# A change to a kernel

A Trainium2 kernel in raw Bass. Each change is traced through the code before it is run; then its result is given, and at the end why.

## The inputs

From the reference program:

~~~python
D_MODEL = 1024
BATCH = 1
SEQ = 512
DEPTH = 1
CHUNK = 64
D_MIX = D_MODEL
S5_WIDTH = 512
S5_GROUP = 16
S5_GROUPS = S5_WIDTH // S5_GROUP
S5_STATE = 64
S5_DT_MIN = 1e-3
S5_DT_MAX = 1e-1
MLA_WIDTH = D_MIX - S5_WIDTH
MLA_HEADS = 8
MLA_NOPE = 64
MLA_ROPE = 32
MLA_V = MLA_WIDTH // MLA_HEADS
Q_LORA = 384
KV_LORA = 256
ROPE_THETA = 10000.0
Q_BLOCK = 128
D_IN = S5_WIDTH + Q_LORA + KV_LORA + MLA_ROPE
PEER_HEADS = 8
PEER_NKEYS = 128
PEER_EXPERTS = PEER_NKEYS * PEER_NKEYS
PEER_QDIM = 256
PEER_HALF = PEER_QDIM // 2
PEER_TOPK = 16
PEER_BLOCK = 128
DEEPNORM_ALPHA = (2.0 * DEPTH) ** 0.25
DEEPNORM_BETA = (8.0 * DEPTH) ** -0.25
NORM_EPS = 1e-6
MASK_VALUE = -1e30
kernel_name = "hybrid_s5_mla_peer_block"
~~~

The reference program's inputs, by name, type and shape:

~~~text
x: float32 [1, 512, 1024]
c: float32 [1, 1024]
positions: int32 [1, 512]
w_ada: float32 [1, 1024, 6144]
b_ada: float32 [1, 6144]
w_in: float32 [1, 1024, 1184]
s5_lambda_re: float32 [1, 32, 64]
s5_lambda_im: float32 [1, 32, 64]
s5_log_dt: float32 [1, 32]
s5_b_re: float32 [1, 32, 64, 16]
s5_b_im: float32 [1, 32, 64, 16]
s5_c_re: float32 [1, 32, 16, 64]
s5_c_im: float32 [1, 32, 16, 64]
s5_d: float32 [1, 512]
s5_w_glu: float32 [1, 512, 512]
s5_b_glu: float32 [1, 512]
mla_q_norm: float32 [1, 384]
mla_w_uq: float32 [1, 384, 768]
mla_kv_norm: float32 [1, 256]
mla_w_ukv: float32 [1, 256, 1024]
gn_s5: float32 [1, 512]
gn_mla: float32 [1, 512]
w_out: float32 [1, 1024, 1024]
ln1_g: float32 [1, 1024]
ln1_b: float32 [1, 1024]
peer_w_query: float32 [1, 1024, 2048]
peer_keys1: float32 [1, 8, 128, 128]
peer_keys2: float32 [1, 8, 128, 128]
peer_u: float32 [1, 16384, 1024]
peer_v: float32 [1, 16384, 1024]
ln2_g: float32 [1, 1024]
ln2_b: float32 [1, 1024]
~~~

## The kernel

This version passes the check below. Parts that the changes do not touch are left out, as marked.

~~~python
import numpy as np
import concourse.bass as bass
from concourse import mybir
F32 = mybir.dt.float32
F32R = mybir.dt.float32r
U32 = mybir.dt.uint32
F16 = mybir.dt.float16
BF16 = mybir.dt.bfloat16
I32 = mybir.dt.int32
ACT = mybir.ActivationFunctionType
ALU = mybir.AluOpType
AXX = mybir.AxisListType.X
P = 128
KB = 1024
T = 512
# ... lines 16 to 18 left out
S5W, GROUPS, GH, NS = 512, 32, 16, 64
SK = S5W // P
NQ = GROUPS // 2
CH = 8
NC = T // CH
QL, KVL, ROPE, NOPE, HEADS, VD = 384, 256, 32, 64, 8, 64
QK, KK = QL // P, KVL // P
D_IN = S5W + QL + KVL + ROPE
NMOD = 6 * D // P
PH, PKEYS, PTOP, PHALF = 8, 128, 16, 128
ALPHA = 2.0 ** 0.25
EPS = 1e-6
SCALE = float(NOPE + ROPE) ** -0.5
# ... lines 32 to 41 left out
for _name, _m in ROWS:
    ROW_AT[_name] = _n
# ... lines 44 to 49 stand in the diff
        self.u_scr = nc.dram_tensor("u_scr", (S5W, T), F32).ap()
# ... lines 51 to 58 left out
    def sb(self, name, shape, at, dtype=F32):
        return self.nc.alloc_sbuf_tensor_at(name, shape, dtype, offset=self.base + int(round(at * KB)))
    def sem(self, name):
        return self.nc.alloc_semaphore(name)
    def sems(self, names):
        return [self.sem(n) for n in names.split()]
class Steps:
    def __init__(self, sem):
        self.eng, self.sem, self.n = None, sem, 0
# ... lines 68 to 74 left out
    def tell(self, ins, sem, n=1, by=1):
        ins.then_inc(sem, by)
        self.eng.wait_ge(sem, n)
def place(k):
    k.ident = k.sb("ident", [P, P], 0)
    k.ones = k.sb("ones", [P, P], 0.5)
    k.cols = k.sb("cols", [P, NROWS + NQ], 1)
# ... lines 82 to 84 left out
    k.eps = k.sb("eps", [P, 3], 1.84375)
# ... lines 86 to 90 left out
    k.w_ada = k.sb("w_ada", [P, 3, DK, 512], 75)
    k.uT = k.sb("uT", [P, SK, CH, NC], 123)
    k.cqT = k.sb("cqT", [P, QK, T], 131)
    k.ckvT = k.sb("ckvT", [P, KK, T], 137)
    k.krT = k.sb("krT", [P, 2, T], 141)
    k.rcos = k.sb("rcos", [P, T], 145)
    k.rsin = k.sb("rsin", [P, T], 147)
# ... lines 98 to 106 left out
    k.zr = k.sb("zr", [P, NQ, CH + 1, GH], 157)
    k.zn = k.sb("zn", [P, NQ, CH + 1, GH], 166)
# ... lines 109 to 117 left out
    k.turn_c = k.sb("turn_c", [P, TURNS, NQ], 195.125)
    k.turn_x = k.sb("turn_x", [P, TURNS, NQ], 195.5)
# ... lines 120 to 126 stand in the diff
    k.s_cols, k.s_s5in, k.s_crep, k.s_ropein, k.s_ident, k.s_tab = k.sems("s_cols s_s5in s_crep s_ropein s_ident s_tab")
# ... lines 128 to 133 stand in the diff
    k.z_ready, k.dt_ready, k.lrd_ready, k.mag_ready, k.rep_ready = k.sems("z_ready dt_ready lrd_ready mag_ready rep_ready")
    k.red_ready, k.sin_ready, k.rope_red, k.rope_sin, k.bb_ready = k.sems("red_ready sin_ready rope_red rope_sin bb_ready")
    k.s_wuq, k.s_wukv, k.s_lncol = k.sems("s_wuq s_wukv s_lncol")
    w_ada = io["w_ada"][0].rearrange("(kt p) n -> p kt n", p=P)
    w_in = io["w_in"][0].rearrange("(kt p) n -> p kt n", p=P)
    PART = [0, 2, 1, 3] + list(range(4, 12))
    @k.block.sync
    def _(sp):
# ... lines 142 to 148 stand in the diff
            sp.dma_start(k.w_in[:, 2 * two:2 * two + 2, :], w_in[:, 2 * two:2 * two + 2, :]).then_inc(k.s_win[two], 16)
# ... lines 150 to 166 left out
        for kt in range(QK):
            sp.dma_start(k.w_qn[:, kt], w_uq[:, kt, :, 0:NOPE]).then_inc(k.s_wuq, 16)
        sp.wait_ge(k.mod_acc_ready, 3)
        for kt in range(KK):
# ... lines 171 to 181 left out
    def _(act):
# ... lines 183 to 219 left out
        act.wait_ge(k.pow_done, 1)
        act.wait_ge(k.xchain_done, 1)
# ... lines 222 to 229 stand in the diff
            if i == 0:
                nc.scalar.activation(dst, ps[0:ROPE, bank, :], ACT.Copy).then_inc(k.kr_ready, 1)
# ... lines 232 to 237 stand in the diff
                    nc.scalar.activation(k.krT[:, j, :], ps[:, 4 + j, :], ACT.Copy)
    @k.block.gpsimd
    def _(pool):
# ... lines 241 to 252 left out
        hr = ROPE // 2
        for r in range(4):
            at = r * ROPE
            nc.gpsimd.tensor_copy(k.rep[:, 0, at:at + ROPE], k.ident[0:ROPE, 0:ROPE])
# ... lines 257 to 262 stand in the diff
        ai = k.api[:, 0, :].unsqueeze(2).broadcast_to([P, NQ, GH])
        for j in range(CH - 2, -1, -1):
# ... lines 265 to 275 left out
    def _(dve):
        step = k.dve_steps.on(dve)
        v = nc.vector
        tt = v.tensor_tensor
# ... lines 280 to 327 left out
        for dst, x1, x2, y1, y2, op in (("cr", sv["nr"], sv["lre"], aim, sv["lim"], ALU.add),
                                        ("ci", aim, sv["lre"], sv["nr"], sv["lim"], ALU.subtract)):
# ... lines 330 to 336 left out
        for dst, m1, m2, op in ((k.xr, cr, ci, ALU.subtract), (k.xi, ci, cr, ALU.add)):
# ... lines 338 to 377 left out
    def _(pe):
        mm = nc.tensor.matmul
        def modulation_row(i):
            pe.wait_ge(wa[i % 3], 16 * (i // 3 + 1))
# ... lines 382 to 387 stand in the diff
            ins.then_inc(k.mod_mm, 1)
        def modulation_columns(i):
# ... lines 390 to 392 left out
            for m in range(4):
                at = 4 * PART[i] + m
                ins = mm(ps[:, 7, at:at + 1], k.modp[:, i % 2, m * P:(m + 1) * P], k.ones[:, 0:1], start=True, stop=True)
            ins.then_inc(k.mod_cols, 1)
        def first_tiles(kt):
            pe.wait_ge(k.ht_ready, kt + 1)
            pe.wait_ge(k.s_win[kt // 2], 16)
# ... lines 400 to 407 stand in the diff
        modulation_columns(1)
# ... lines 409 to 416 left out
        for kt in range(4, DK):
# ... lines 418 to 421 left out
        for i, (_, cols, bank) in enumerate(LATER):
# ... lines 423 to 432 left out
            if i == 2:
# ... lines 434 to 436 left out
                for j in range(2):
                    ins = mm(ps[:, 4 + j, :], k.rep[:, j, :], k.kr32[:, :], start=True, stop=True)
                ins.then_inc(k.seq_out, 1)
# ... lines 440 to 457 stand in the diff
    k.rkv = k.sb("rkv", [P, T], 121)
    k.mag = k.sb("mag", [P, NQ, NC + 1], 195.5)
    k.brow = k.sb("brow", [P, 2, 512], 38)
    k.modrow = k.sb("modrow", [P, 2, 512], 42)
# ... lines 462 to 468 stand in the diff
    k.probT = k.sb("probT", [P, 2, TT, P], 86)
# ... lines 470 to 474 left out
NOPE_AT = (slice(0, NOPE), slice(NOPE, P))
# ... lines 476 to 491 stand in the diff
                         bass.AP(b_ada.tensor, b_ada.offset + (4 + g) * 512, [[0, 32], [4 * 512, 2], [1, 512]])).then_inc(k.s_brow, 16)
        sp.dma_start(u_scr.rearrange("(m p) t -> p m t", p=P),
                     k.uT[:, :, :, :].rearrange("p m s c -> p m (s c)")).then_inc(k.s_uout, 16)
# ... lines 495 to 504 left out
        for r in range(4):
            sp.dma_start(k.kh[MASK_AT[r], r::4, :],
                         bass.AP(mask.tensor, mask.offset + ROPE * T, [[T, ROPE], [0, 2], [1, T]])).then_inc(k.s_mask, 16)
# ... lines 508 to 513 stand in the diff
        pool.wait_ge(k.bpad_zero, 1)
        for part, x in enumerate((k.xr, k.xi)):
            for g2 in range(2):
                half = slice(g2 * NS, (g2 + 1) * NS)
# ... lines 518 to 529 stand in the diff
        n = 0
        def evac(pairs, n):
            act.wait_ge(k.a2_out, n + 1)
# ... lines 533 to 550 stand in the diff
            n += 1
# ... lines 552 to 555 left out
    def _(dve):
        step = k.dve_steps.on(dve)
        v = nc.vector
# ... lines 559 to 572 stand in the diff
            c0, s0, c1, s1 = tc[:, :, 0:n], ts[:, :, 0:n], tc[:, :, n:2 * n], ts[:, :, n:2 * n]
            t0, t1 = k.sct[:, 0, :, 0:n], k.sct[:, 1, :, 0:n]
            tt(c1, c0, c, ALU.mult)
            tt(t0, s0, s, ALU.mult)
            tt(s1, s0, c, ALU.mult)
# ... lines 578 to 586 stand in the diff
        ins.then_inc(k.cqn_ready, 1)
        dve.wait_ge(k.mod_tail, 1)
        dve.wait_ge(k.s_brow, 64)
# ... lines 590 to 625 stand in the diff
        tt(t0, br, ts, ALU.mult)
# ... lines 627 to 631 left out
        for part, b in enumerate((k.ir, k.ii)):
# ... lines 633 to 651 stand in the diff
                    pe.wait_ge(k.a2_evac, n - 3)
                for q in range(4):
                    ins = nc.tensor.transpose(ps[:, n % 4, q * P:(q + 1) * P],
# ... lines 655 to 675 stand in the diff
                ins = mm(ps[:, n % 4], k.w_qn[:, kt, 2 * i:2 * i + 2].rearrange("p h c -> p (h c)"), k.cqn[:, kt],
# ... lines 677 to 688 stand in the diff
                ins = mm(ps[:, 4 + b, (q % 4) * P:(q % 4 + 1) * P], (k.xtr, k.xti)[part][:, q],
# ... lines 690 to 710 stand in the diff
            pe.wait_ge(k.a2_evac, n - 3)
# ... lines 712 to 716 left out
        for i in range(TT):
            pe.wait_ge(k.a2_evac, n - 3)
            for kt in range(KK):
                ins = mm(ps[:, n % 4], k.ckvn[:, kt, i * P:(i + 1) * P], k.w_v[:, kt].rearrange("p h c -> p (h c)"),
# ... lines 721 to 726 stand in the diff
    mm = nc.tensor.matmul
    jobs = [(qb, h) for qb in range(TT) for h in range(HEADS)]
    TURN_AT = {2 + 2 * j: j for j in range(5)}
    SB = (0, 1, 2, 7)
    @k.block.tensor
    def _(pe):
        def scores(i):
            qb, h = jobs[i]
# ... lines 735 to 746 stand in the diff
            ins.then_inc(k.pt_out, 1)
        def values(i):
            qb, h = jobs[i]
# ... lines 750 to 752 left out
            for kb in range(qb + 1):
                ins = mm(ps[:, 5 + qb % 2, h * VD:(h + 1) * VD], k.probT[:, i % 2, kb], k.v[:, kb, h, :],
# ... lines 755 to 760 stand in the diff
            if 2 <= i < len(jobs) + 2:
# ... lines 762 to 765 left out
    def _(act):
# ... lines 767 to 790 left out
        for part, x in enumerate((k.ir, k.ii)):
# ... lines 792 to 796 left out
    def _(dve):
        v = nc.vector
        tt = v.tensor_tensor
        def turn_back(n):
            zr, zi, wr, wi = k.ir[:, :, 1:], k.ii[:, :, 1:], k.sct[:, 0, :, 1:], k.sct[:, 1, :, 1:]
            tc, ts = k.turn[:, 0], k.turn[:, 1]
# ... lines 803 to 809 left out
            elif n == 3:
                tt(wi, wi, tc, ALU.mult)
                dve.wait_ge(k.turned, 3)
                tt(zr, zr, wr, ALU.subtract).then_inc(k.turned, 1)
            elif n == 4:
# ... lines 815 to 820 stand in the diff
            dve.wait_ge(k.pv_out, HEADS * (qb + 1))
            tt(k.y_mla[:, qb].rearrange("p (h c) -> p h c", c=VD), ps[:, 5 + qb % 2].rearrange("p (h c) -> p h c", c=VD),
               k.rinv[:, qb * HEADS:(qb + 1) * HEADS].unsqueeze(2).broadcast_to([P, HEADS, VD]), ALU.mult).then_inc(k.o_evac, 1)
        for i, (qb, h) in enumerate(jobs):
# ... lines 825 to 828 left out
# ... lines 829 to 850 stand in the diff
    k.sq5 = k.sb("sq5", [P, SK, T], 14)
# ... lines 852 to 875 left out
XB = [(5, 6), (7, 0), (1, 2), (3, 0)]
# ... lines 877 to 879 left out
def mix(nc, io, k, ps):
# ... lines 881 to 891 left out
    mm = nc.tensor.matmul
# ... lines 893 to 912 left out
        for name, dst in (("ln1_g", k.ln_g), ("ln1_b", k.ln_b)):
            a = io[name]
            sp.dma_start(dst[:, :], bass.AP(a.tensor, a.offset, [[0, P], [1, D]])).then_inc(k.s_ln1, 16)
        for dst, row in ((k.shift_row, k.mod_scr[0, 2:4]), (k.h_row, k.mod_scr[1, 0:2])):
# ... lines 917 to 929 left out
        step = k.pool_steps.on(pool)
        tt = nc.gpsimd.tensor_tensor
# ... lines 932 to 934 left out
        for kt in range(SK):
# ... lines 936 to 1016 left out
        step = k.dve_steps.on(dve)
        v = nc.vector
        tt = v.tensor_tensor
# ... lines 1020 to 1028 left out
        for kt in range(SK):
# ... lines 1030 to 1072 left out
    def _(pe):
# ... lines 1074 to 1093 left out
        def turn(t):
            pe.wait_ge(k.xn_ready, t + 1)
            for half in range(2):
                for j in range(4):
                    kt = 4 * half + j
# ... lines 1099 to 1105 stand in the diff
        state_outputs(1)
# ... lines 1107 to 1148 left out
TD = T - SP
DT = TD // P
CHK = 32
HOTS = 4
BATCH = 16
GROUPS4 = TD // HOTS
# ... lines 1155 to 1160 stand in the diff
    k.iota = k.sb("iota", [P, PKEYS], 3)
# ... lines 1162 to 1177 left out
    k.utl = [k.sb(f"utl{i}", [P, DK, P], at, F32R) for i, at in enumerate((62, 66, 106))]
# ... lines 1179 to 1186 stand in the diff
    k.tops = k.sb("tops", [P, 2, PH, PTOP], 88)
    k.topc = k.sb("topc", [P, 2, PH, PTOP], 89, U32)
    k.cabf = k.sb("cabf", [P, 2, PH * PTOP], 90)
# ... lines 1190 to 1200 left out
    k.stage = k.sb("stage", [P, 2, PKEYS, CHK], 110)
# ... lines 1202 to 1219 left out
def query(nc, io, k, ps):
# ... lines 1221 to 1223 left out
    mm = nc.tensor.matmul
# ... lines 1225 to 1269 left out
        for half in range(2):
# ... lines 1271 to 1294 left out
    def _(act):
# ... lines 1296 to 1300 left out
        for n, (kind, g, i, b) in enumerate(k.items):
            act.wait_ge(k.q_out, n + 1)
            if kind == "q":
                dst = k.qT[:, g % 2, i]
            else:
                dst = k.s_all[:, i, 2 * g:2 * g + 2].rearrange("p a b c -> p (a b c)")
# ... lines 1307 to 1309 left out
            if kind == "q" and g == PAIRS - 1 and i >= 2:
                act.wait_ge(k.s_u[i - 2], 16)
                nc.scalar.activation(k.uth[i - 2][:, :, :], k.u_raw[:, i - 2], ACT.Copy).then_inc(k.uth_done, 1)
# ... lines 1313 to 1324 stand in the diff
    return steps
def experts(nc, io, k, ps, out):
# ... lines 1327 to 1341 left out
    mm = nc.tensor.matmul
    NCH = TD // CHK
    PER_CH = CHK // HOTS
    PER_BATCH = BATCH // HOTS
# ... lines 1346 to 1353 left out
        for half in range(2):
# ... lines 1355 to 1434 left out
        for half in range(2):
# ... lines 1436 to 1441 left out
        tt = nc.gpsimd.tensor_tensor
# ... lines 1443 to 1469 left out
    def _(act):
# ... lines 1471 to 1495 left out
        def evacuate_g(n):
            ch, at = n // PER_CH, n % PER_CH * HOTS
# ... lines 1498 to 1507 left out
        def split_w_high(n):
            act.wait_ge(k.w_done, n + 1)
# ... lines 1510 to 1516 stand in the diff
        copy(y_sp, k.h_row[:, :]).then_inc(k.h_sp, 1)
# ... lines 1518 to 1614 left out
    def _(dve):
        v = nc.vector
        tt = v.tensor_tensor
        step = k.dve_steps.on(dve)
        done = {"rows": 0}
# ... lines 1620 to 1625 stand in the diff
# ... lines 1626 to 1639 left out
            ins.then_inc(k.row_used, 1)
# ... lines 1641 to 1647 stand in the diff
            vals = {(h, d): k.vals[:, it % 2, 2 * j + h, d] for h, d in lists}
            idx = {(h, d): k.idx[:, it % 2, 2 * j + h, d] for h, d in lists}
            dve.wait_ge(k.q_evac, k.item_at["s", j, it])
            for x in lists:
                ins = v.max(vals[x][:, 0:8], s[x])
            step(ins)
            for x in lists:
                v.max_index(idx[x][:, 0:8], vals[x][:, 0:8], s[x])
            for h, d in lists:
                ins = v.match_replace(k.s2[:, h, d], vals[h, d][:, 0:8], s[h, d], BIG_NEG)
            step(ins)
            for h, d in lists:
                ins = v.max(vals[h, d][:, 8:16], k.s2[:, h, d])
# ... lines 1661 to 1671 stand in the diff
                ins = v.max(tops[h][:, 0:8], cands[h])
            step(ins)
            for h in two:
                v.max_index(topc[h][:, 0:8], tops[h][:, 0:8], cands[h])
            for h in two:
                ins = v.match_replace(k.cand2[:, h], tops[h][:, 0:8], cands[h], BIG_NEG)
            step(ins)
            for h in two:
                ins = v.max(tops[h][:, 8:16], k.cand2[:, h])
            step(ins)
            for h in two:
                ins = v.max_index(topc[h][:, 8:16], tops[h][:, 8:16], k.cand2[:, h])
            step(ins)
        def routing(it, rows):
            tops = k.tops[:, it % 2]
            step(v.tensor_copy(best, tops[:, :, 0]))
            tt(tops, tops, best.unsqueeze(2).broadcast_to([P, PH, PTOP]), ALU.subtract).then_inc(k.exp6_in, 1)
# ... lines 1689 to 1696 stand in the diff
                v.tensor_copy(idxf, k.idx[:, it % 2, :, side, :])
                step(tt(e3, k.cabf[:, side].unsqueeze(2).broadcast_to([P, PH * PTOP, PTOP]),
                        iota16.unsqueeze(1).broadcast_to([P, PH * PTOP, PTOP]), ALU.is_equal))
                step(tt(e4, e4, idxf.unsqueeze(2).broadcast_to([P, PH, PTOP, PTOP]), ALU.mult))
                ins = v.tensor_reduce(k.route[:, it, side], e3, AXX, ALU.add)
                if side == 0 or it == 0:
                    step(ins)
                if side == 0:
                    use_rows(rows[1])
                elif it:
                    ins.then_inc(k.route_ready, 1)
            if it == 0:
                v.scalar_tensor_tensor(k.row_at[:, :], k.route[:, 0, 0], float(PKEYS), k.route[:, 0, 1],
                                       ALU.mult, ALU.add).then_inc(k.rows_at, 1)
            dve.wait_ge(k.exp6_done, it + 1)
            step(v.tensor_reduce(gsum, tops, AXX, ALU.add))
            step(v.reciprocal(gsum, gsum))
            gate = k.route[:, it, 2] if it else k.gate_sp[:, :]
            ins = tt(gate.rearrange("p (h c) -> p h c", h=PH), tops,
                     gsum.unsqueeze(2).broadcast_to([P, PH, PTOP]), ALU.mult)
            if it:
                ins.then_inc(k.route_ready, 1)
                dve.wait_ge(k.route_ready, 2 * it)
            else:
                step(ins)
# ... lines 1722 to 1756 left out
        def normal(t):
            dve.wait_ge(k.ln_sq, TT + t + 1)
            step(v.reciprocal(k.rstd2[:, t:t + 1], k.rstd2[:, t:t + 1]))
# ... lines 1760 to 1776 stand in the diff
            routing(it, rows[4:])
        v.tensor_copy(k.iota_b[:, :, :], k.iota[:, :].unsqueeze(1).broadcast_to([P, BATCH, PKEYS]))
        dve.wait_ge(k.rt_evac, 1)
        for t in range(DT):
            at = slice(t * P, (t + 1) * P)
# ... lines 1782 to 1817 left out
        for half in range(2):
# ... lines 1819 to 1821 left out
def build(nc, io, out):
# ... lines 1823 to 1825 left out
# ... lines 1826 to 1832 stand in the diff
                part()
# ... lines 1834 to 1836 left out
def rope_rows():
    inv = np.float32(10000.0) ** (-np.arange(0, ROPE, 2, dtype=np.float32) / np.float32(ROPE))
    sign = np.repeat(np.array([-1.0, 1.0], np.float32), ROPE // 2)
    first = np.repeat(np.array([1.0, 0.0], np.float32), P // 2)
    return np.stack([np.tile(inv, 8), np.tile(sign, 4), first, np.ones(P, np.float32)], 1).astype(np.float32)
def by_column(inputs):
    cols = [np.asarray(inputs[name]).reshape(-1, P).T for name, _ in ROWS]
    cols.append(np.repeat(np.asarray(inputs["s5_log_dt"]).reshape(NQ, 2).T, NS, axis=0))
    return np.ascontiguousarray(np.concatenate(cols, axis=1))
# ... lines 1846 to 1849 left out
    rows = np.zeros((2, ROPE, T), np.float32)
# ... lines 1851 to 1859 left out
def kernel(**inputs):
# ... lines 1861 to 1864 left out
    for name in _INS + ["b_ada", "rope_rows", "mask_rows", "xT", "cols", "s5_b", "s5_c", "keysT", "ln_cols"]:
# ... lines 1866 to 1881 left out
        elif name == "peer_u":
# ... lines 1883 to 1885 left out
            io["peer_uT"] = nc.dram_tensor("in_peer_uT", blocks.shape, F32, kind="ExternalInput").ap()
# ... lines 1887 to 1889 left out
        io[name] = nc.dram_tensor("in_" + name, a.shape, mybir.dt.from_np(a.dtype), kind="ExternalInput").ap()
# ... lines 1891 to 1893 left out
~~~

## The check

Each version is built for the chip and then run in the instruction-level simulator with its race detector on. The run must end, and the outputs must be finite and agree with the reference within bounds. A version can fail by a data race, a semaphore race, a deadlock, NaN or inf, wrong values, a read of memory that it has not written, or a refusal by the build. The simulator fills memory that was never written with NaN and refuses most reads of bytes that still belong to an earlier tile.

## Change 1, to the kernel above

~~~diff
--- before.py
+++ after.py
@@ -44,6 +44,7 @@
     _n += _m
 NROWS = _n
 TURNS = 6
+WARM = 20
 class Plan:
     def __init__(self, nc):
         self.nc = nc
@@ -120,7 +121,8 @@
     k.c_lay = k.sb("c_lay", [P, 2, NQ, GH], 131)
     k.dtmp = k.sb("dtmp", [P, 2, NQ, GH], 133)
     k.ptmp = k.sb("ptmp", [P, 2, NQ, GH], 135)
-    k.brow = k.sb("brow", [P, 2, 512], 200)
+    k.sq = k.sb("sq", [P, QK + KK, T], 196)
+    k.perm = k.sb("perm", [P, P], 206)
 def bc(ap, shape):
     return ap.broadcast_to(shape)
 def condition(nc, io, k, ps):
@@ -128,6 +130,7 @@
     k.modp_evac, k.mod_acc_ready, k.mod_tail, k.mod_cols, k.mod_read = k.sems("modp_evac mod_acc_ready mod_tail mod_cols mod_read")
     k.s_brow, k.pow_done, k.xchain_done, k.turn_red, k.turn_ready = k.sems("s_brow pow_done xchain_done turn_red turn_ready")
     wa = [k.sem(f"w_ada_in{i}") for i in range(3)]
+    wa_rest = [k.sem(f"w_ada_rest{i}") for i in range(2)]
     k.s_xt = [k.sem(f"s_xt{i}") for i in range(2)]
     k.s_win = [k.sem(f"s_win{i}") for i in range(4)]
     k.seq_out, k.seq_evac, k.ccol_ready, k.mod_mm, k.ht_ready, k.kr_ready = k.sems("seq_out seq_evac ccol_ready mod_mm ht_ready kr_ready")
@@ -142,7 +145,12 @@
         def load_w_ada(i):
             if i >= 3:
                 sp.wait_ge(k.mod_mm, i - 2) if i < 11 else sp.wait_ge(k.mod_acc_ready, 1)
-            sp.dma_start(k.w_ada[:, i % 3], w_ada[:, :, PART[i] * 512:(PART[i] + 1) * 512]).then_inc(wa[i % 3], 16)
+            cols = slice(PART[i] * 512, (PART[i] + 1) * 512)
+            if i < 2:
+                sp.dma_start(k.w_ada[:, i, 0:4], w_ada[:, 0:4, cols]).then_inc(wa[i], 16)
+                sp.dma_start(k.w_ada[:, i, 4:], w_ada[:, 4:, cols]).then_inc(wa_rest[i], 16)
+            else:
+                sp.dma_start(k.w_ada[:, i % 3], w_ada[:, :, cols]).then_inc(wa[i % 3], 16)
         def load_x(half):
             sp.dma_start(k.hT[:, 4 * half:4 * half + 4, :], io["xT"][:, 4 * half:4 * half + 4, :]).then_inc(k.s_xt[half], 16)
         def load_w_in(two):
@@ -222,8 +230,10 @@
         for dst, _, bank in FIRST:
             src = ps[:, bank, :]
             if bank < 1 + SK:
-                src = src.rearrange("p (c s) -> p s c", s=CH)
-            ins = nc.scalar.activation(dst, src, ACT.Copy)
+                ins = nc.scalar.activation(dst, src.rearrange("p (c s) -> p s c", s=CH), ACT.Copy)
+            else:
+                nc.scalar.activation(k.sq[:, bank - 1 - SK], src, ACT.Square)
+                ins = nc.scalar.activation(dst, src, ACT.Copy)
             ins.then_inc(k.seq_evac, 1)
         for i, (dst, _, bank) in enumerate(LATER):
             act.wait_ge(k.seq_out, 2 + i if i < 3 else 3 + i)
@@ -232,6 +242,7 @@
                 evac_row(7)
             else:
                 nc.scalar.activation(dst, ps[:, bank, :], ACT.Copy)
+                nc.scalar.activation(k.sq[:, QK + i - 1 if i < 3 else QK - 1], ps[:, bank, :], ACT.Square)
             if i == 2:
                 act.wait_ge(k.seq_out, 5)
                 for j in range(2):
@@ -257,6 +268,9 @@
             nc.gpsimd.tensor_copy(k.rep[:, 1, at:at + hr], k.ident[0:ROPE, hr:ROPE])
             ins = nc.gpsimd.tensor_copy(k.rep[:, 1, at + hr:at + ROPE], k.ident[0:ROPE, 0:hr])
         ins.then_inc(k.rep_ready, 1)
+        turned, plain = (a[:, :].rearrange("p (r two c) -> p r two c", two=2, c=hr) for a in (k.perm, k.ident))
+        nc.gpsimd.tensor_copy(turned[:, :, 0], plain[:, :, 1])
+        nc.gpsimd.tensor_copy(turned[:, :, 1], plain[:, :, 0])
         step = k.pool_steps.on(pool)
         pool.wait_ge(k.bb_ready, 2)
         ar = k.apr[:, 0, :].unsqueeze(2).broadcast_to([P, NQ, GH])
@@ -382,6 +396,8 @@
             if i >= 1:
                 pe.wait_ge(k.modp_evac, i)
             for kt in range(DK):
+                if i < 2 and kt == 4:
+                    pe.wait_ge(wa_rest[i], 16)
                 g = kt % 4
                 ins = mm(ps[32 * g:32 * g + 32, 0, :], k.c_pad[:, kt, :], k.w_ada[:, i % 3, kt, :],
                          start=(kt < 4), stop=(kt >= 4), tile_position=(0, 32 * g))
@@ -400,8 +416,10 @@
             for _, cols, bank in FIRST:
                 ins = mm(ps[:, bank, :], k.w_in[:, kt, cols], k.hT[:, kt, :], start=(kt == 0), stop=(kt == DK - 1))
             return ins
+        pe.wait_ge(k.s_tab, 1)
+        for _ in range(WARM):
+            mm(ps[:, 6, 0:P], k.ident[:, :], k.ident[:, :], start=True, stop=True)
         pe.wait_ge(k.ccol_ready, 1)
-        pe.wait_ge(k.s_tab, 1)
         modulation_row(0)
         modulation_columns(0)
         modulation_row(1)
@@ -440,18 +458,17 @@
 def place_attention(k):
     k.xtr = k.sb("xtr", [P, NQ, P], 22)
     k.xti = k.sb("xti", [P, NQ, P], 30)
-    k.kt32 = k.sb("kt32", [2 * GH, NQ, CH * GH], 38)
+    k.kt32 = k.sb("kt32", [P, NQ // 4, CH * GH], 106.5)
     k.qh = [k.sb(f"qh{i}", [P, HEADS // 2, T], at) for i, at in enumerate((46, 149))]
     k.m1 = k.sb("m1", [P, GROUPS, CH * GH], 54)
     k.ut = k.sb("ut", [P, GROUPS, NC], 70)
     k.w_qn = k.sb("w_qn", [P, QK, HEADS, NOPE], 78)
     k.w_qr = k.sb("w_qr", [P, QK, 2, 2, 2, ROPE], 84)
-    k.w_sw = k.sb("w_sw", [P, QK, 2, 2, 2, ROPE], 87)
+    k.q_raw = k.sb("q_raw", [P, 2, T], 200)
     k.w_kn = k.sb("w_kn", [P, KK, HEADS, NOPE], 90)
     k.w_v = k.sb("w_v", [P, KK, HEADS, VD], 94)
     k.ir = k.sb("ir", [P, NQ, NC + 1], 98)
     k.ii = k.sb("ii", [P, NQ, NC + 1], 102.125)
-    k.sq = k.sb("sq", [P, QK + KK, T], 98)
     k.cqn = k.sb("cqn", [P, QK, T], 109)
     k.ckvn = k.sb("ckvn", [P, KK, T], 115)
     k.rq = k.sb("rq", [P, T], 119)
@@ -462,7 +479,7 @@
     k.turn = k.sb("turn", [P, 2, NQ, NC], 175)
     k.kh = k.sb("kh", [P, HEADS, T], 6)
     k.v = k.sb("v", [P, TT, HEADS, VD], 131)
-    k.bpad = k.sb("bpad", [P, 2, NQ, 2, GH], 200)
+    k.bpad = k.sb("bpad", [P, 2, NQ, 2, GH], 98)
     k.ropet = k.sb("ropet", [P, T], 204)
     k.sct = k.sb("sct", [P, 2, NQ, NC + 1], 183)
     k.prob = k.sb("prob", [P, 4, T], 78)
@@ -476,16 +493,20 @@
 ROPE_AT = [slice(at, at + ROPE) for at in (64, 0, 96, 32)]
 MASK_AT = [slice(at, at + ROPE) for at in (96, 32, 64, 0)]
 def project(nc, io, k, ps):
+    k.over = k.s_xt + k.s_win + [k.turn_red, k.turn_ready, k.pow_done, k.xchain_done, k.s_cols, k.s_s5in, k.s_crep, k.s_ropein, k.dt_ready,
+                                 k.lrd_ready, k.mag_ready, k.red_ready, k.sin_ready, k.rope_red, k.rope_sin, k.bb_ready, k.z_ready,
+                                 k.kr_ready, k.rep_ready, k.mod_cols, k.mod_read, k.ht_ready, k.seq_evac]
     k.s_mask, k.modrow_ready, k.s_modrow, k.s_modc, k.spad_zero = k.sems("s_mask modrow_ready s_modrow s_modc spad_zero")
-    k.s_uout, k.s_m1, k.wsw_ready, k.sq_ready = k.sems("s_uout s_m1 wsw_ready sq_ready")
+    k.s_uout, k.s_m1, k.q_raw_ready, k.kr_done = k.sems("s_uout s_m1 q_raw_ready kr_done")
     k.a2_out, k.a2_evac, k.d2_out, k.d2_evac, k.cqn_ready, k.ckvn_ready = k.sems("a2_out a2_evac d2_out d2_evac cqn_ready ckvn_ready")
     k.bpad_zero, k.bpad_ready, k.m1_zero = k.sems("bpad_zero bpad_ready m1_zero")
     s_ut = k.sem("s_ut")
-    H2 = ROPE // 2
     mm = nc.tensor.matmul
     u_scr = k.u_scr
     @k.block.sync
     def _(sp):
+        for sem in k.over:
+            sp.sem_clear(sem)
         b_ada = io["b_ada"]
         for g in range(4):
             sp.dma_start(k.brow[32 * g:32 * g + 32, :, :],
@@ -508,6 +529,15 @@
         sp.wait_ge(k.s_modrow, 16)
         scr = k.mod_scr
         sp.dma_start(k.modc[:, 3 * DK:5 * DK], bass.AP(scr.tensor, scr.offset + D, [[1, P], [P, 2 * DK]]), allow_slow_non_contiguous=True).then_inc(k.s_modc, 16)
+        sp.wait_ge(k.m1_zero, 1)
+        sp.wait_ge(k.d2_evac, 1)
+        m1 = k.m1[:, :, :].rearrange("p (b g two) n -> p b g two n", g=4, two=2)
+        for s in range(CH):
+            for g in range(4):
+                for g2 in range(2):
+                    at = 2 * GH * g + GH * g2
+                    sp.dma_start(m1[s * GH:(s + 1) * GH, :, g, g2, s * GH:],
+                                 k.kt32[at:at + GH, :, 0:(CH - s) * GH]).then_inc(k.s_m1, 16)
     @k.block.gpsimd
     def _(pool):
         nc.gpsimd.memset(k.bpad[:, :, :, :, :], 0.0).then_inc(k.bpad_zero, 1)
@@ -518,12 +548,8 @@
                 ins = nc.gpsimd.tensor_copy(k.bpad[half, part, :, g2, :], x[half, :, CH - 1, :])
         ins.then_inc(k.bpad_ready, 1)
         pool.wait_ge(k.bpad_ready, 1)
-        pool.wait_ge(k.s_wuq, 16 * (HEADS + QK))
-        w_qr, w_sw = (w[:, :, :, :, :, :].rearrange("p k i two h c -> p (k i two h) c") for w in (k.w_qr, k.w_sw))
-        nc.gpsimd.tensor_copy(w_sw[:, :, 0:H2], w_qr[:, :, H2:])
-        nc.gpsimd.tensor_copy(w_sw[:, :, H2:], w_qr[:, :, 0:H2]).then_inc(k.wsw_ready, 1)
         nc.gpsimd.memset(k.m1[:, :, :], 0.0).then_inc(k.m1_zero, 1)
-        pool.wait_ge(k.d2_out, 8)
+        pool.wait_ge(k.d2_out, 9)
         nc.gpsimd.memset(k.spad[:, :, :, :, :], 0.0).then_inc(k.spad_zero, 1)
     @k.block.scalar
     def _(act):
@@ -533,18 +559,31 @@
             for dst, src in pairs:
                 ins = nc.scalar.activation(dst, src, ACT.Copy)
             ins.then_inc(k.a2_evac, 1)
+        act.wait_ge(k.a2_out, 1)
+        nc.scalar.activation(k.rq[:, :], ps[:, 0], ACT.Sqrt, scale=1.0 / (QL * SCALE ** 2), bias=k.eps[:, 1:2]).then_inc(k.a2_evac, 1)
+        act.wait_ge(k.a2_out, 2)
+        nc.scalar.activation(k.rkv[:, :], ps[:, 1], ACT.Sqrt, scale=1.0 / KVL, bias=k.eps[:, 0:1]).then_inc(k.a2_evac, 1)
+        n = 2
         for dst in (k.xtr, k.xti):
             for b in range(4):
                 evac([(dst[:, 4 * b:4 * b + 4].rearrange("p q n -> p (q n)"), ps[:, n % 4])], n)
                 n += 1
-        act.wait_ge(k.a2_out, n + 1)
-        nc.scalar.activation(k.rq[:, :], ps[:, 0], ACT.Sqrt, scale=1.0 / (QL * SCALE ** 2), bias=k.eps[:, 1:2]).then_inc(k.a2_evac, 1)
-        act.wait_ge(k.a2_out, n + 2)
-        nc.scalar.activation(k.rkv[:, :], ps[:, 1], ACT.Sqrt, scale=1.0 / KVL, bias=k.eps[:, 0:1]).then_inc(k.a2_evac, 1)
-        n += 2
+        act.wait_ge(k.d2_out, 1)
+        nc.scalar.activation(k.kt32[:, :, :].rearrange("p q n -> p (q n)"), ps[:, 4], ACT.Copy).then_inc(k.d2_evac, 1)
         for i in range(4):
             evac([(k.qh[i // 2][rows, 2 * (i % 2) + odd], ps[rows, n % 4]) for odd, rows in enumerate(NOPE_AT)], n)
             n += 1
+        for j in range(8):
+            part, b = j // 4, j % 4
+            act.wait_ge(k.d2_out, 2 + j)
+            src = ps[:, 4 + b].rearrange("p (q two c) -> p q two c", two=2, c=NC)
+            for g2 in range(2):
+                half = slice(g2 * NS, (g2 + 1) * NS)
+                ins = nc.scalar.activation((k.ir, k.ii)[part][half, 4 * b:4 * b + 4, 1:], src[half, :, g2, :], ACT.Copy)
+            ins.then_inc(k.d2_evac, 1)
+        for i in range(2):
+            act.wait_ge(k.d2_out, 10 + i)
+            nc.scalar.activation(k.q_raw[:, i], ps[:, 4 + 2 * i], ACT.Copy).then_inc(k.q_raw_ready, 1)
         act.wait_ge(k.mod_tail, 1)
         for i in range(4):
             evac([(k.kh[rows, 2 * i + odd], ps[rows, n % 4]) for odd, rows in enumerate(NOPE_AT)], n)
@@ -559,14 +598,7 @@
         tt = v.tensor_tensor
         qcol = k.cols[:, ROW_AT["mla_q_norm"]:]
         kcol = k.cols[:, ROW_AT["mla_kv_norm"]:]
-        for i in range(QK + KK):
-            x = k.cqT[:, i] if i < QK else k.ckvT[:, i - QK]
-            tt(k.sq[:, i], x, x, ALU.mult).then_inc(k.sq_ready, 1)
-        dve.wait_ge(k.a2_out, 8)
-        dve.wait_ge(k.bpad_ready, 1)
         tc, ts = k.turn[:, 0], k.turn[:, 1]
-        v.memset(tc[:, :, 0:1], 1.0)
-        step(v.memset(ts[:, :, 0:1], 0.0))
         def ladder(i):
             n = 1 << i
             c, s = (a[:, i].unsqueeze(2).broadcast_to([P, NQ, n]) for a in (k.turn_c, k.turn_s))
@@ -578,9 +610,7 @@
             step(tt(t1, c0, s, ALU.mult))
             tt(c1, c1, t0, ALU.subtract)
             step(tt(s1, s1, t1, ALU.add))
-        for i in range(3):
-            ladder(i)
-        dve.wait_ge(k.a2_evac, 9)
+        dve.wait_ge(k.a2_evac, 1)
         step(v.reciprocal(k.rq[:, :], k.rq[:, :]))
         for i in range(QK):
             ins = v.scalar_tensor_tensor(k.cqn[:, i], k.cqT[:, i], qcol[:, i:i + 1], k.rq[:, :], ALU.mult, ALU.mult)
@@ -590,36 +620,40 @@
         for r in range(2):
             ins = v.scalar_tensor_tensor(k.modrow[:, r], ps[:, 6 + r], k.consts[:, 2 + r:3 + r], k.brow[:, r], ALU.add, ALU.add)
         step.tell(ins, k.modrow_ready)
-        dve.wait_ge(k.a2_evac, 10)
+        dve.wait_ge(k.a2_evac, 2)
         step(v.reciprocal(k.rkv[:, :], k.rkv[:, :]))
         for i in range(KK):
             ins = v.scalar_tensor_tensor(k.ckvn[:, i], k.ckvT[:, i], kcol[:, i:i + 1], k.rkv[:, :], ALU.mult, ALU.mult)
         ins.then_inc(k.ckvn_ready, 1)
-        for i in range(3, TURNS):
+        tt(k.ropet[:, :], k.krT[:, 1], k.rsin[:, :], ALU.mult)
+        step(tt(k.krT[:, 0], k.krT[:, 0], k.rcos[:, :], ALU.mult))
+        for r in range(4):
+            rows = ROPE_AT[r]
+            ins = tt(k.kh[rows, r::4, :], k.krT[rows, 0].unsqueeze(1).broadcast_to([ROPE, 2, T]),
+                     k.ropet[rows, :].unsqueeze(1).broadcast_to([ROPE, 2, T]), ALU.add)
+        step.tell(ins, k.kr_done)
+        dve.wait_ge(k.a2_out, 10)
+        dve.wait_ge(k.bpad_ready, 1)
+        v.memset(tc[:, :, 0:1], 1.0)
+        step(v.memset(ts[:, :, 0:1], 0.0))
+        for i in range(TURNS):
             ladder(i)
         v.tensor_copy(k.mag[:, :, 1:], k.mag8[:, :].unsqueeze(2).broadcast_to([P, NQ, NC]))
         step(v.memset(k.mag[:, :, 0:1], 0.0))
         def rope_q(i):
-            dve.wait_ge(k.d2_out, 8 + 2 * i + 2)
+            dve.wait_ge(k.d2_out, 12 + i)
+            dve.wait_ge(k.q_raw_ready, i + 1)
             q = ps[:, 4 + 2 * i]
             tt(k.ropet[:, :], ps[:, 4 + 2 * i + 1], k.rsin[:, :], ALU.mult)
             step(tt(q, q, k.rcos[:, :], ALU.mult))
             for r in range(4):
                 rows = ROPE_AT[r]
                 ins = tt(k.qh[i][rows, r], q[rows], k.ropet[rows, :], ALU.add)
-            step.tell(ins, k.d2_evac, 8 + 2 * i + 2, by=2)
+            step.tell(ins, k.d2_evac, 10 + i)
         dve.wait_ge(k.d2_out, 1)
         v.memset(k.ir[:, :, 0:1], 0.0)
         v.memset(k.ii[:, :, 0:1], 0.0)
-        for j in range(8):
-            part, b = j // 4, j % 4
-            dve.wait_ge(k.d2_out, j + 1)
-            src = ps[:, 4 + b].rearrange("p (q two c) -> p q two c", two=2, c=NC)
-            for g2 in range(2):
-                half = slice(g2 * NS, (g2 + 1) * NS)
-                ins = v.tensor_copy((k.ir, k.ii)[part][half, 4 * b:4 * b + 4, 1:], src[half, :, g2, :])
-            ins.then_inc(k.d2_evac, 1)
-        dve.wait_ge(k.d2_evac, 8)
+        dve.wait_ge(k.d2_evac, 9)
         rope_q(0)
         rope_q(1)
         br, bi, t0, t1 = k.ir[:, :, 1:], k.ii[:, :, 1:], k.sct[:, 0, :, 1:], k.sct[:, 1, :, 1:]
@@ -633,19 +667,14 @@
             w, m, b = (a.rearrange("p q c -> p (q c)") for a in (k.sct[:, part], k.mag[:, :, :], b[:, :, :]))
             ins = v.tensor_tensor_scan(w, m, b, 0.0, ALU.mult, ALU.add)
         step(ins)
-        dve.wait_ge(k.s_modrow, 16)
-        for b in range(4):
-            dve.wait_ge(k.d2_out, 12 + b + 1)
-            v.tensor_copy(k.kt32[:, 4 * b:4 * b + 4].rearrange("p q n -> p (q n)"), ps[0:2 * GH, 4 + b]).then_inc(k.d2_evac, 1)
-        tt(k.ropet[:, :], k.krT[:, 1], k.rsin[:, :], ALU.mult)
-        step(tt(k.krT[:, 0], k.krT[:, 0], k.rcos[:, :], ALU.mult))
-        for r in range(4):
-            rows = ROPE_AT[r]
-            tt(k.kh[rows, r::4, :], k.krT[rows, 0].unsqueeze(1).broadcast_to([ROPE, 2, T]),
-               k.ropet[rows, :].unsqueeze(1).broadcast_to([ROPE, 2, T]), ALU.add)
     @k.block.tensor
     def _(pe):
         n = 0
+        for tiles in (range(QK), range(QK, QK + KK)):
+            for i in tiles:
+                ins = mm(ps[:, n % 4], k.ones[:, :], k.sq[:, i], start=(i == tiles[0]), stop=(i == tiles[-1]))
+            ins.then_inc(k.a2_out, 1)
+            n += 1
         for src in (k.xr, k.xi):
             for b in range(4):
                 if n >= 4:
@@ -655,21 +684,23 @@
                                               src[:, 4 * b + q].rearrange("p s h -> p (s h)"), k.ident[:, :])
                 ins.then_inc(k.a2_out, 1)
                 n += 1
-        for tiles in (range(QK), range(QK, QK + KK)):
-            pe.wait_ge(k.sq_ready, tiles[-1] + 1)
-            pe.wait_ge(k.a2_evac, n - 3)
-            for i in tiles:
-                ins = mm(ps[:, n % 4], k.ones[:, :], k.sq[:, i], start=(i == tiles[0]), stop=(i == tiles[-1]))
-            ins.then_inc(k.a2_out, 1)
-            n += 1
         for r in range(2):
             for g in range(4):
                 at = (4 * r + g) * 512
                 ins = mm(ps[32 * g:32 * g + 32, 6 + r, :], k.ones[:, 0:32], k.mod_acc[:, at:at + 512], start=True, stop=True,
                          tile_position=(0, 32 * g))
         ins.then_inc(k.mod_tail, 1)
+        pe.wait_ge(k.bpad_ready, 1)
+        for b in range(4):
+            for part, z in enumerate((k.zr, k.zn)):
+                for g in range(4):
+                    q = 4 * b + g
+                    ins = mm(ps[32 * g:32 * g + 32, 4, b * P:(b + 1) * P], k.bpad[:, part, q].rearrange("p a b -> p (a b)"),
+                             z[:, q, 0:CH].rearrange("p s h -> p (s h)"), start=(part == 0), stop=(part == 1),
+                             tile_position=(0, 32 * g))
+        ins.then_inc(k.d2_out, 1)
         pe.wait_ge(k.cqn_ready, 1)
-        pe.wait_ge(k.wsw_ready, 1)
+        pe.wait_ge(k.s_wuq, 16 * (HEADS + QK))
         for i in range(4):
             pe.wait_ge(k.a2_evac, n - 3)
             for kt in range(QK):
@@ -677,12 +708,14 @@
                          start=(kt == 0), stop=(kt == QK - 1))
             ins.then_inc(k.a2_out, 1)
             n += 1
-        pe.wait_ge(k.a2_evac, 8)
+        pe.wait_ge(k.a2_evac, 10)
         pe.wait_ge(s_ut, 16 * CH)
         for j in range(8):
             part, b = j // 4, j % 4
             if j >= 4:
-                pe.wait_ge(k.d2_evac, j - 3)
+                pe.wait_ge(k.d2_evac, j - 2)
+            elif j == 0:
+                pe.wait_ge(k.d2_evac, 1)
             elif j == 2:
                 pe.wait_ge(k.modrow_ready, 1)
             for q in range(4 * b, 4 * b + 4):
@@ -690,21 +723,15 @@
                          k.ut[:, 2 * q:2 * q + 2].rearrange("p a b -> p (a b)"), start=True, stop=True)
             ins.then_inc(k.d2_out, 1)
         for i in range(2):
-            for sw in range(2):
-                pe.wait_ge(k.d2_evac, 5 + 2 * i + sw)
-                for kt in range(QK):
-                    w = (k.w_sw if sw else k.w_qr)[:, kt, i].rearrange("p two h c -> p (two h c)")
-                    ins = mm(ps[:, 4 + 2 * i + sw], w, k.cqn[:, kt], start=(kt == 0), stop=(kt == QK - 1))
-                ins.then_inc(k.d2_out, 1)
-        pe.wait_ge(k.bpad_ready, 1)
-        for b in range(4):
-            pe.wait_ge(k.d2_evac, 8 + 2 * (b // 2) + 2)
-            for q in range(4 * b, 4 * b + 4):
-                out = ps[0:2 * GH, 4 + b, (q % 4) * P:(q % 4 + 1) * P]
-                for part, z in enumerate((k.zr, k.zn)):
-                    ins = mm(out, k.bpad[:, part, q].rearrange("p a b -> p (a b)"),
-                             z[:, q, 0:CH].rearrange("p s h -> p (s h)"), start=(part == 0), stop=(part == 1))
+            pe.wait_ge(k.d2_evac, 6 + 2 * i)
+            for kt in range(QK):
+                w = k.w_qr[:, kt, i].rearrange("p two h c -> p (two h c)")
+                ins = mm(ps[:, 4 + 2 * i], w, k.cqn[:, kt], start=(kt == 0), stop=(kt == QK - 1))
             ins.then_inc(k.d2_out, 1)
+        for i in range(2):
+            pe.wait_ge(k.d2_evac, 7 + 2 * i)
+            pe.wait_ge(k.q_raw_ready, i + 1)
+            mm(ps[:, 5 + 2 * i], k.perm[:, :], k.q_raw[:, i], start=True, stop=True).then_inc(k.d2_out, 1)
         pe.wait_ge(k.s_wukv, 16 * 2 * KK)
         pe.wait_ge(k.ckvn_ready, 1)
         for i in range(4):
@@ -721,6 +748,7 @@
                          start=(kt == 0), stop=(kt == KK - 1))
             ins.then_inc(k.a2_out, 1)
             n += 1
+        k.a2_all = n
 def attend(nc, io, k, ps):
     k.sc_out, k.pt_out, k.pv_out, k.nmax_ready, k.exp_done, k.pt_evac = k.sems("sc_out pt_out pv_out nmax_ready exp_done pt_evac")
     k.o_evac, k.rinv_done, k.turned, k.spad_ready, k.s_gate = k.sems("o_evac rinv_done turned spad_ready s_gate")
@@ -735,12 +763,16 @@
             n = (qb + 1) * P
             if i >= 4:
                 pe.wait_ge(k.exp_done, i - 3)
+            elif i < 3:
+                pe.wait_ge(k.a2_evac, k.a2_all - 3 + i)
             mm(ps[:, SB[i % 4], 0:n], k.qh[h // 4][:, h % 4, qb * P:n], k.kh[:, h, 0:n], start=True, stop=True).then_inc(k.sc_out, 1)
         def transposes(i):
             qb, h = jobs[i]
             pe.wait_ge(k.exp_done, i + 1)
             if i >= 2:
                 pe.wait_ge(k.pt_evac, i - 1)
+            elif i == 0:
+                pe.wait_ge(k.a2_evac, k.a2_all)
             for kb in range(qb + 1):
                 ins = nc.tensor.transpose(ps[:, 3 + i % 2, kb * P:(kb + 1) * P], k.prob[:, i % 4, kb * P:(kb + 1) * P],
                                           k.ident[:, :])
@@ -755,6 +787,8 @@
                          start=(kb == 0), stop=(kb == qb))
             ins.then_inc(k.pv_out, 1)
         pe.wait_ge(k.s_mask, 16 * 12)
+        pe.wait_ge(k.kr_done, 1)
+        pe.wait_ge(k.d2_evac, 11)
         for i in range(len(jobs) + 3):
             if i < len(jobs):
                 scores(i)
@@ -815,6 +849,8 @@
                 dve.wait_ge(k.turned, 4)
                 tt(zi, zi, wi, ALU.add).then_inc(k.turned, 1)
         def evac_out(qb):
+            if qb == 0:
+                dve.wait_ge(k.s_m1, 16 * 8 * CH)
             dve.wait_ge(k.exp_done, HEADS * (qb + 1))
             v.reciprocal(k.rinv[:, qb * HEADS:(qb + 1) * HEADS], k.rsum[:, qb * HEADS:(qb + 1) * HEADS]).then_inc(k.rinv_done, 1)
             dve.wait_ge(k.rinv_done, qb + 1)
@@ -829,22 +865,14 @@
             if i >= HEADS + 5 and (i - 5) % HEADS == 0:
                 evac_out((i - 5) // HEADS - 1)
         evac_out(TT - 1)
-    over = k.s_xt + k.s_win + [k.s_brow, k.turn_red, k.turn_ready, k.pow_done, k.xchain_done, k.s_cols, k.s_s5in, k.s_crep, k.s_ropein, k.dt_ready, k.lrd_ready, k.mag_ready, k.red_ready,
-                               k.sin_ready, k.rope_red, k.rope_sin, k.bb_ready, k.z_ready, k.kr_ready, k.rep_ready]
     @k.block.sync
     def _(sp):
-        for sem in over:
-            sp.sem_clear(sem)
         scr = k.mod_scr
+        sp.wait_ge(k.sc_out, 1)
         sp.dma_start(k.gate[:, :], bass.AP(scr.tensor, scr.offset, [[0, P], [1, D]])).then_inc(k.s_gate, 16)
-        m1 = k.m1[:, :, :].rearrange("p (q two) n -> p q two n", two=2)
-        for s in range(CH):
-            for g2 in range(2):
-                sp.dma_start(m1[s * GH:(s + 1) * GH, :, g2, s * GH:],
-                             k.kt32[g2 * GH:(g2 + 1) * GH, :, 0:(CH - s) * GH]).then_inc(k.s_m1, 16)
-        sp.wait_ge(k.s_m1, 16 * 2 * CH)
+        sp.wait_ge(k.s_m1, 16 * 8 * CH)
         sp.wait_ge(k.sc_out, len(jobs))
-    for sem in over:
+    for sem in k.over:
         nc.release_semaphore(sem)
 def place_mix(k):
     k.w_glu = k.sb("w_glu", [P, SK, S5W], 6)
@@ -1099,7 +1127,7 @@
                     ins = nc.tensor.transpose(ps[:, XB[t][half], j * P:(j + 1) * P], k.x1[:, t, kt * P:(kt + 1) * P], k.ident[:, :])
                 ins.then_inc(k.xt_out, 1)
         pe.wait_ge(k.spad_ready, 1)
-        pe.wait_ge(k.s_m1, 16 * 2 * CH)
+        pe.wait_ge(k.s_m1, 16 * 8 * CH)
         pe.wait_ge(k.exp_done, HEADS * TT)
         pe.wait_ge(k.pt_evac, HEADS * TT)
         state_outputs(0)
@@ -1155,6 +1183,8 @@
 NBATCH = TD // BATCH
 HOT_FROM, HOT_TO = 57, 113
 SLOTS = PH * PTOP
+WIDE, NARROW = 4, 4
+NCAND = WIDE * PTOP + (PTOP - WIDE) * NARROW
 RING = 8
 W_UP = 2.0 ** 14
 def place_peer(k):
@@ -1179,8 +1209,8 @@
     k.acts = k.sb("acts", [P, 4, TD], 70)
     k.ring = [k.sb(f"ring{i}", [P, D], 142 + 4 * i) for i in range(RING)]
     k.junk = [k.sb(f"junk{i}", [P, D], at, BF16) for i, at in enumerate((76, 180))]
-    k.cand = k.sb("cand", [P, 2, PTOP, PTOP], 78)
-    k.cand2 = k.sb("cand2", [P, 2, PTOP * PTOP], 80)
+    k.cand = k.sb("cand", [P, 2, NCAND], 78)
+    k.cand2 = k.sb("cand2", [P, 2, NCAND], 80)
     k.s2 = k.sb("s2", [P, 2, 2, PKEYS], 82)
     k.vals = k.sb("vals", [P, 2, PH, 2, PTOP], 84)
     k.idx = k.sb("idx", [P, 2, PH, 2, PTOP], 86, U32)
@@ -1313,12 +1343,12 @@
 def row_steps():
     steps = [[] for _ in range(2 * NBLK)]
     for j in range(2 * SLOTS):
-        if j < 33:
-            at = 8 + 1.3 * j
-        elif j < 105:
-            at = 53 + (j - 33) * 0.777
+        if j < 53:
+            at = 7 + 0.86 * j
+        elif j < 125:
+            at = 53 + (j - 53) * 0.777
         elif j < SLOTS:
-            at = 109 + (j - 105) * 0.5
+            at = 109 + (j - 125) * 0.5
         else:
             at = NBLK + 1 + (j - SLOTS) * 0.875
         steps[int(at)].append(j)
@@ -1510,7 +1540,7 @@
             if n >= 4:
                 act.wait_ge(k.y_mm, n - 3)
             copy(k.wh[n % 4][:, :], k.w_f[:, n % 2]).then_inc(k.wh_done, 1)
-        EXP_AT = {5: 0, 12: 1, 30: 2, 49: 3}
+        EXP_AT = {5: 0, 12: 1, 29: 2, 48: 3}
         act.wait_ge(k.wql_done, PH)
         act.wait_ge(k.q_evac, k.items_all)
         act.wait_ge(k.h_row_ready, 1)
@@ -1620,6 +1650,8 @@
         idxf = ps[:, 5, 0:P].rearrange("p (h c) -> p h c", h=PH)
         cab = ps[:, 5, P:3 * P].bitcast(U32).rearrange("p (d c) -> p d c", d=2)
         iota16, best, gsum = ps[:, 5, 3 * P:3 * P + PTOP], ps[:, 5, 3 * P + 16:3 * P + 24], ps[:, 5, 3 * P + 24:3 * P + 32]
+        first_vals = ps[:, 5, 3 * P + 32:3 * P + 64].rearrange("p (h c) -> p h c", h=2)
+        place_f, start_f = ps[:, 5, 0:P], ps[:, 5, P:2 * P]
         def use_row():
             j = done["rows"]
             done["rows"] += 1
@@ -1641,7 +1673,7 @@
         def use_rows(n):
             for _ in range(n):
                 use_row()
-        def topk(it, j):
+        def topk(it, j, in_psum=True):
             two = (0, 1)
             lists = [(h, side) for h in two for side in (0, 1)]
             s = {(h, d): k.s_all[:, it, 2 * j + h, d] for h, d in lists}
@@ -1661,11 +1693,18 @@
             step(ins)
             for h, d in lists:
                 v.max_index(idx[h, d][:, 8:16], vals[h, d][:, 8:16], k.s2[:, h, d])
-            for h in two:
-                ins = tt(k.cand[:, h], vals[h, 0].unsqueeze(2).broadcast_to([P, PTOP, PTOP]),
-                         vals[h, 1].unsqueeze(1).broadcast_to([P, PTOP, PTOP]), ALU.add)
+            pair = k.vals[:, it % 2, 2 * j:2 * j + 2]
+            first = pair[:, :, 0]
+            if in_psum:
+                step(v.tensor_copy(first_vals, first))
+                first = first_vals
+            for rows, n, at in ((slice(0, WIDE), PTOP, slice(0, WIDE * PTOP)), (slice(WIDE, PTOP), NARROW, slice(WIDE * PTOP, NCAND))):
+                shape = [P, 2, rows.stop - rows.start, n]
+                ins = tt(k.cand[:, :, at].rearrange("p h (a b) -> p h a b", b=n),
+                         first[:, :, rows].unsqueeze(3).broadcast_to(shape),
+                         pair[:, :, 1, 0:n].unsqueeze(2).broadcast_to(shape), ALU.add)
             step(ins)
-            cands = [k.cand[:, h].rearrange("p a b -> p (a b)") for h in two]
+            cands = [k.cand[:, h] for h in two]
             tops = [k.tops[:, it % 2, 2 * j + h] for h in two]
             topc = [k.topc[:, it % 2, 2 * j + h] for h in two]
             for h in two:
@@ -1689,8 +1728,14 @@
             use_rows(rows[0])
             c = k.topc[:, it % 2].rearrange("p h c -> p (h c)")
             v.tensor_scalar(cab[:, 0], c, 4, None, ALU.logical_shift_right)
-            step(v.tensor_scalar(cab[:, 1], c, PTOP - 1, None, ALU.bitwise_and))
+            v.tensor_copy(place_f, c)
+            step(v.tensor_scalar(cab[:, 1], c, 2, None, ALU.logical_shift_right))
             step(v.tensor_copy(k.cabf[:, :, :], cab))
+            shift = WIDE * PTOP // NARROW - WIDE
+            step(v.scalar_tensor_tensor(k.cabf[:, 0], k.cabf[:, 1], -float(shift), k.cabf[:, 0], ALU.add, ALU.max))
+            step(v.tensor_scalar(start_f, k.cabf[:, 0], float(NARROW), float(NARROW * shift), ALU.mult, ALU.add))
+            step(v.scalar_tensor_tensor(k.cabf[:, 1], k.cabf[:, 0], float(PTOP), start_f, ALU.mult, ALU.min))
+            step(tt(k.cabf[:, 1], place_f, k.cabf[:, 1], ALU.subtract))
             for side in range(2):
                 e3 = k.eq[:, :, :]
                 e4 = e3.rearrange("p (h c) a -> p h c a", h=PH)
@@ -1760,17 +1805,17 @@
             v.tensor_scalar(k.nmu2[:, t:t + 1], k.mv2[:, t, 0:1], k.rstd2[:, t:t + 1], -1.0, ALU.mult, ALU.mult).then_inc(k.nmu2_ready, 1)
         dve.wait_ge(k.s_x1out, 16 * TT)
         for j in range(3):
-            topk(0, j)
-            topk(1, j)
-        topk(0, 3)
+            topk(0, j, in_psum=False)
+            topk(1, j, in_psum=False)
+        topk(0, 3, in_psum=False)
         dve.wait_ge(k.q_evac, k.items_all)
         dve.wait_ge(k.iota_done, 3)
         v.tensor_copy(iota16, k.iota16[:, :])
         routing(0, (0, 0))
         dve.wait_ge(k.h_sp, 1)
         topk(1, 3)
-        routing(1, (2, 2))
-        for it, rows in ((2, (3, 3, 3, 0, 3, 3)), (3, (3, 3, 2, 0, 3, 3))):
+        routing(1, (3, 3))
+        for it, rows in ((2, (5, 5, 5, 2, 4, 4)), (3, (5, 5, 4, 2, 3, 3))):
             for j in range(4):
                 topk(it, j)
                 use_rows(rows[j])
@@ -1826,7 +1871,7 @@
     ps = nc.alloc_psum_tensor("ps", [P, 8, 512], F32)
     parts = [lambda: condition(nc, io, k, ps), lambda: project(nc, io, k, ps), lambda: attend(nc, io, k, ps),
              lambda: mix(nc, io, k, ps), lambda: query(nc, io, k, ps), lambda: experts(nc, io, k, ps, out)]
-    for stage in (parts[0:1], parts[1:2], parts[2:6]):
+    for stage in (parts[0:1], parts[1:6]):
         with nc.Block() as block:
             k.block = block
             for part in stage:
~~~

### Trace

1. The hunks, in order.
   - `WARM = 20`. `brow` leaves 200; `sq` goes to 196 and `perm` to 206.
   - `wa_rest`: the first two w_ada loads are split at kt 4.
   - ACT squares into `sq` during condition. Pool builds `perm`. PE runs 20 warm matmuls into bank 6.
   - `kt32` becomes [P,4,128] at 106.5, `q_raw` sits at 200, `bpad` moves to 98, and `w_sw` goes.
   - `k.over` is cleared at the start of project and the m1 DMAs move there.
   - The sq matmuls come first (a2 numbers 0 and 1). kt32 becomes d2 number 1, ACT evacuates ir/ii, and `perm` replaces `w_sw`.
   - Attend gains `kr_done`, `d2_evac` and `a2_all` waits.
   - Candidates shrink to NCAND, decoding changes, and the row schedule changes.
   - `build` merges project and attend into one block.

2. Are the split loads counted right? `wa[0]` and `wa[1]` still rise by 16 per load. kt 4..7 wait for `wa_rest[i]` at 16, one DMA on each semaphore. Each half is covered before its read.

3. Is `ident` ready for the warm matmuls? `pe.wait_ge(k.s_tab, 1)` precedes them, but the writer of `s_tab` is left out, so this stays undecided. Bank 6 is later restarted by PE itself with `start=(kt == 0)`.

4. Who writes `sq`? FIRST banks 5 and 6 give `sq[0]` and `sq[1]`. LATER i=1, 2, 3 give `sq[3]`, `sq[4]`, `sq[2]`, so all five are covered if LATER holds ckv, ckv, cq in that order (not printed). The end of condition's block stands between these writes and project's first matmul.

5. Space overlaps.
   - `sq` covers 196 to 206. `mag` (195.5 to 199.5625), `q_raw` (200 to 204) and `ropet` (204 to 206) lie on it.
   - `ropet` is written after `dve.wait_ge(k.a2_evac, 2)`, which follows both sq groups; `mag` and `q_raw` come later still.
   - `bpad` (98 to 102) lies under `ir` (98 to 102.0625). PE has read bpad by `d2_out` 1, and DVE's memset waits 1 while ACT's first copy waits 2.
   - `ii` ends at 106.1875, below `kt32` at 106.5 to 108.5; `cqn` starts at 109.

6. The d2 count. kt32 makes 1, the eight j groups 2..9, q raw 10 and 11, perm 12 and 13. ACT raises `d2_evac` to 1 and then 2..9; DVE waits 9 and then tells 10 and 11. Bank 4 at j=4 needs j=0's evacuation, count 2, and `j - 2` is 2. q raw i=0 reuses bank 4 after j=4, count 6; perm reuses bank 5 after 7; i=1 uses 8 and 9. All agree.

7. kt32 matmuls. Quadrant g of bank 4 gets part 0 with start and then part 1 for each b; a later start clears bits only, and the Trainium skill's PSUM page says data stays. Row 32g+16·g2 at block b is group 2(4b+g)+g2, matching `(b g two)`. There are 64 DMAs, 1024 counts, and every waiter uses `16 * 8 * CH` = 1024.

8. `perm` swaps 16-row halves in each 32-row block and is symmetric, so the product equals the old w_sw result. `q_raw_ready` holds DVE's in-place write of the bank until ACT has copied it.

9. DVE's rope moved ahead of the `a2_out` 10 wait. It writes kh after `mod_tail`, and its rows are disjoint from ACT's NOPE rows. The turn tables still wait for `a2_out` 10 and `bpad_ready`.

10. With the block boundary gone, is each PSUM bank free when attend starts? Banks 4..7 are covered by `pe.wait_ge(k.d2_evac, 11)`. For banks 0..3 the numbers n are: sq 0, 1; transposes 2..9; qh 10..13; kh 14..17; v 18..21. So `k.a2_all` is 22.

11. The v matmuls write `ps[:, n % 4]`: n=18 bank 2, n=19 bank 3, n=20 bank 0, n=21 bank 1. An evacuation of n raises `a2_evac` to n+1. Bank 0 is therefore free at 21 and bank 1 at 22.

12. Scores write `ps[:, SB[i % 4], 0:n]` with SB = (0, 1, 2, 7) after `pe.wait_ge(k.a2_evac, k.a2_all - 3 + i)`. For i=0 that is bank 0 at 19, where 21 is needed. For i=1 it is bank 1 at 20, where 22 is needed. For i=2 it is bank 2 at 21, where 19 suffices. The formula assumes the last four banks run 0, 1, 2, 3, which needs a total divisible by 4; 22 is not.

13. Does another wait close it? The waits before scores(0) are `s_mask` 192, `kr_done` 1 and `d2_evac` 11. The first is DMA. The other two come from DVE, whose chain waits on `q_raw_ready` 2 and `d2_evac` 9, raised by ACT before its kh and v copies. PE's own v matmul n=21 waits only for 18. `transposes(0)` waits for 22, but is issued for a later bank and after scores(0). The v copies' own lines are left out, yet a2_evac 22 can be reached only if they count in this numbering, and the PE bank index is printed.

14. Consequence: the copy of v block 2 out of bank 0 (n=20) and the scores(0) matmul into columns 0..127 of bank 0 have no edge between them; likewise v block 3 and scores(1) in bank 1. The PSUM page makes a TensorE write and another engine's read of one bank and quadrant a collision. If DVE is slow, the timing may keep them apart, but no line does.

15. Candidates. 4·16+12·4 = 112; rows from 4 on need at most 3 columns for a top 16. Decoding: c=63 gives max(3, 3)=3, start 48, column 15; c=64 gives max(4, 4)=4, start 64, column 0; c=111 gives row 15, start 108, column 3. `place_f` and `start_f` reuse bank 5 only after stepped reads. Rows: 6+25+22 = 53, matching `j < 53`.

16. Clears: `k.over` is cleared at project's start, after condition's block; no printed project line waits on a member. Release comes in attend.

17. Weighed: the missing edge on banks 0 and 1 stands on every schedule for a detector that follows ordering, and is met at attend's first score. Wrong values would be its consequence. `s_tab` and the base address stay unseen. The forecast is a data race in PSUM.

Verdict before the run: it fails with a data race (chance of passing: 8 in 100).

### Result

The version failed with a data race.

~~~text
PsumBankConflict: PSUM bank conflict (core 0): Activation READ(ps) and the earlier PE WRITE(ps) both use PSUM bank 0, partitions 0-31, and nothing orders them: the earlier instruction is PE instruction #328 and engine Activation is only synchronized with PE instructions through #325.
Prior Instruction I-1487 :  PE Matmult wait:S[a2_evac]>=19 out=[dt.float32@ps_set:[[4096, 128], [1, 128]]] in=[dt.float32@kh_117_set:[[4096, 128], [1, 128]], dt.float32@qh0_98_set:[[2048, 128], [1, 128]]] start_tensor_calc=True stop_tensor_calc=True tile_size=(128, 128) tile_position=(0, 0)  update:S[sc_out]++1
Current Instruction I-1177 : ACT Activation wait:S[a2_out]>=21 out=[dt.float32@v_118_set+1024:[[2048, 128], [1, 512]]] in=[dt.float32@ps_set:[[4096, 128], [1, 512]], 0, 1, 0] func=ActivationFunctionType.Copy  update:S[a2_evac]++1
~~~

## Trying a fix

Steps 12 and 14 found it. Prior PE instruction #328 is scores(0), waiting a2_evac>=19; the current Activation, waiting a2_out>=21, is the n=20 copy out of bank 0. The repair must supply counts 21 for bank 0 and 22 for bank 1; 22 also covers bank 2.

~~~diff
--- before.py
+++ after.py
@@ -764,6 +764,6 @@
             if i >= 4:
                 pe.wait_ge(k.exp_done, i - 3)
-            elif i < 3:
-                pe.wait_ge(k.a2_evac, k.a2_all - 3 + i)
+            elif i < 2:
+                pe.wait_ge(k.a2_evac, k.a2_all - 1 + i)
             mm(ps[:, SB[i % 4], 0:n], k.qh[h // 4][:, h % 4, qb * P:n], k.kh[:, h, 0:n], start=True, stop=True).then_inc(k.sc_out, 1)
         def transposes(i):
~~~

scores(0) now waits for 21 and scores(1) for 22, the counts raised by the last copies out of banks 0 and 1. Queue order carries 22 to scores(2) and bank 2. ACT needs no score to make those copies, so no cycle arises. No space or count total changes. The remaining risk is a second fault, hidden so far, in the merged block's left-out lines or in the candidate decoding; a pass is likelier than not. Chance of passing: 77 in 100.

The patched version passed the check.

The pass confirms, in the simulator and not on a chip, that waits of 21 and 22 order the last v copies before the scores in banks 0 and 1. The patch cures both pairs; the bank 1 pair was not tested alone. It gives up the start of the first score at 19, before those two copies end. That ACT needs no score for those copies rests partly on left-out lines.

## Why change 1 failed

The deciding rule is in the Trainium skill's PSUM page: a TensorE write and a ScalarE read of one bank and quadrant must be kept apart by a semaphore. In the earlier kernel project was a block of its own, so the boundary before attend ordered the copies; `parts[1:6]` removes it. By that page a chip is harmed whenever the two overlap: `PSUM_COLLISION` and wrong data. That overlap is not run.

The trace in hindsight. The forecast was right. Steps 10 to 12 decided it, and step 13 ruled out the other waits. The result settles step 13's doubt about one of the left-out v copies: the message shows it in this numbering. The bank 1 pair of step 14 follows from the same arithmetic; no message names it, and the patched version orders it too. Steps 3 and 4 rested on left-out lines (`s_tab`, LATER); the failing run alone does not settle them, while the simulator raised no objection to them in the patched version.

To carry over. When two stages are merged into one block and waits replace the boundary, recompute for each reused PSUM bank the last group that used it and the count that frees it. A total not divisible by the ring length (22 over 4 banks) shifts which bank frees first.
